# A change to a kernel

A Trainium2 kernel in Tile for eight cores. Each change is traced through the code before it is run; then its result is given, and at the end why.

## The inputs

From the reference program:

~~~python
D_MODEL = 1024
BATCH = 1
SEQ = 256
DEPTH = 2
GRID_W = 64
HEAD_DIM = 64
POOL_WIDTH = D_MODEL // 4
POOL_WINDOWS = (2, 4, 8, 16)
POOL_GROUP = POOL_WIDTH // len(POOL_WINDOWS)
RWKV_WIDTH = D_MODEL // 4
RWKV_HEADS = RWKV_WIDTH // HEAD_DIM
DECAY_LORA = 32
AAA_LORA = 32
GATE_LORA = 64
GN_EPS = 64e-5
RWKV_IN = 3 * RWKV_WIDTH + 2 * DECAY_LORA + 2 * AAA_LORA + GATE_LORA
ATTN_WIDTH = D_MODEL // 2
ATTN_HEADS = ATTN_WIDTH // HEAD_DIM
ATTN_KV_HEADS = ATTN_HEADS // 4
ATTN_KV_WIDTH = ATTN_KV_HEADS * HEAD_DIM
Q_BLOCK = 128
ROPE_THETA = 10000.0
QK_EPS = 1e-6
IN_WIDTH = POOL_WIDTH + RWKV_IN + ATTN_WIDTH + 2 * ATTN_KV_WIDTH
N_GROUPS = 4
EXPERTS_PER_GROUP = 8
N_EXPERTS = N_GROUPS * EXPERTS_PER_GROUP
TOP_K = 2
EXPERT_HIDDEN = D_MODEL // 2
MOE_BLOCK = 256
DEEPNORM_ALPHA = float((2 * DEPTH) ** 0.25)
DEEPNORM_BETA = float((8 * DEPTH) ** -0.25)
LN_EPS = 1e-5
kernel_name = "hybrid_pool_rwkv7_axialgqa_hiermoe_encoder"
~~~

The reference program's inputs, by name, type and shape, before any split over the cores:

~~~text
x: bfloat16 [1, 256, 1024]
w_in: bfloat16 [2, 1024, 1984]
mu_prev: bfloat16 [2, 960]
mu_next: bfloat16 [2, 960]
pool_w: bfloat16 [2, 4, 64, 64]
pool_scale: bfloat16 [2, 256]
rw_w0: bfloat16 [2, 2, 256]
rw_w_up: bfloat16 [2, 2, 32, 256]
rw_a0: bfloat16 [2, 2, 256]
rw_a_up: bfloat16 [2, 2, 32, 256]
rw_g_up: bfloat16 [2, 64, 256]
rw_k_k: bfloat16 [2, 256]
rw_k_a: bfloat16 [2, 256]
rw_r_k: bfloat16 [2, 4, 64]
rw_gn_g: bfloat16 [2, 256]
rw_gn_b: bfloat16 [2, 256]
q_norm: bfloat16 [2, 64]
k_norm: bfloat16 [2, 64]
w_o: bfloat16 [2, 1024, 1024]
ln1_g: bfloat16 [2, 1024]
ln1_b: bfloat16 [2, 1024]
router_group: bfloat16 [2, 1024, 4]
router_group_b: bfloat16 [2, 4]
router_expert: bfloat16 [2, 1024, 32]
router_expert_b: bfloat16 [2, 32]
exp_gate: bfloat16 [2, 32, 1024, 512]
exp_up: bfloat16 [2, 32, 1024, 512]
exp_down: bfloat16 [2, 32, 512, 1024]
ln2_g: bfloat16 [2, 1024]
ln2_b: bfloat16 [2, 1024]
~~~

## The kernel

This version passes the check below. Parts that the changes do not touch are left out, as marked.

~~~python
import math
import numpy as np
import ml_dtypes
import concourse.bass as bass
import concourse.tile as tile
from concourse import mybir
BF = mybir.dt.bfloat16
F32 = mybir.dt.float32
ACT = mybir.ActivationFunctionType
ALU = mybir.AluOpType
AX = mybir.AxisListType
GROUPS = [list(range(8))]
HEADS = ("core_b", "hbm")
L = 2
KAPPA = -math.exp(-0.5)
ALPHA = float(4 ** 0.25)
GN_EPS = 64e-5
QK_EPS = 1e-6
LN_EPS = 1e-5
CAP = 64
NPC = 20
def input_shard_spec():
    return {
        "pool_w": (None, HEADS, None, None),
        "rw_w_up": (None, None, None, HEADS),
        "rw_a_up": (None, None, None, HEADS),
        "rw_g_up": (None, None, HEADS),
        "exp_gate": (None, ("core_a", "core_b", "hbm"), None, None),
        "exp_up": (None, ("core_a", "core_b", "hbm"), None, None),
        "exp_down": (None, ("core_a", "core_b", "hbm"), None, None),
    }
def _consts():
# ... lines 33 to 43 left out
    core, corem, sel = [], [], []
# ... lines 45 to 61 left out
        st, inc = strict[:64, :64], incl[:64, :64]
# ... lines 63 to 79 left out
    core = np.stack(core).astype(ml_dtypes.bfloat16)
# ... lines 81 to 83 left out
    row, col = tt // 64, tt % 64
# ... lines 85 to 90 left out
    scan = np.tile((tt % 64 != 0).astype(float), (128, 1))
    iota = np.tile(np.arange(CAP) + 1.0, (128, 1))
# ... lines 93 to 96 left out
    cb = np.concatenate([np.eye(128), t[:, None] < t[None, :], scan[:, :128], np.tile(np.eye(64) - 1 / 64, (2, 1)), np.full((128, 64), 1 / 64), same64.astype(float)], 1).astype(ml_dtypes.bfloat16)
    return core, sel, cf, cb
def kernel(tc: tile.TileContext, ins: dict, outs: list) -> None:
    nc = tc.nc
    V, S, P, G = nc.vector, nc.scalar, nc.tensor, nc.gpsimd
# ... lines 102 to 109 left out
    vpid = nc.vector.partition_id()
    apid = nc.scalar.partition_id()
    with tc.sbuf_pool(name="sb", bufs=1) as sb, tc.sbuf_pool(name="we", bufs=10) as we, \
            tc.sbuf_pool(name="iv", bufs=6) as ivp, \
            tc.psum_pool(name="pp", bufs=4) as pp, tc.psum_pool(name="pq", bufs=2) as pq, tc.psum_pool(name="pg2", bufs=1) as pg2:
        def T(shape, dt, name, tag=None):
            return sb.tile(list(shape), dt, name=name, tag=tag or name)
        def ps(shape=(128, 512), dt=F32):
            return pp.tile(list(shape), dt, name="ps", tag="ps")
        def pt2(shape=(128, 512), dt=F32):
            return pq.tile(list(shape), dt, name="pt2", tag="pt2")
        def dma(o, i):
            nc.sync.dma_start(out=o, in_=i)
        A_ = lambda o, i: nc.scalar.dma_start(out=o, in_=i)
        Q_ = lambda o, i: nc.gpsimd.dma_start(out=o, in_=i)
# ... lines 125 to 137 left out
        def load_wi(l, ev0=None):
            wA, wB = (we.tile([128, 8, 5, 64], BF, name="wexp", tag="wexp") for _ in range(2))
            w = ins["w_in"][l].rearrange("(k p) n -> p k n", p=128)
            h, hk = pid % 4, pid // 4
            def ld(ev, o, i):
                d = nc.sync.dma_start(out=o, in_=i)
                if ev is not None:
                    after(d, ev)
# ... lines 146 to 153 left out
            def part(n, ev):
                for t, q, off in cols[3 * n:3 + 5 * n]:
                    ld(ev, t[:, :, q, :], w[:, :, bass.ds(off, 64)])
# ... lines 157 to 159 left out
        def prep_wi(l, ev0=None):
            wis[l] = load_wi(l, ev0)
# ... lines 162 to 165 left out
        for n_, (base, n, src) in enumerate((
            (0, 30, ins["mu_prev"][:, :].rearrange("l (u c) -> (l u) c", c=64)),
            (30, 30, ins["mu_next"][:, :].rearrange("l (u c) -> (l u) c", c=64)),
            (60, 16, ins["rw_w0"][:, :, :].rearrange("l d (u c) -> (l d u) c", c=64)),
            (76, 16, ins["rw_a0"][:, :, :].rearrange("l d (u c) -> (l d u) c", c=64)),
            (92, 8, ins["rw_k_k"][:, :].rearrange("l (u c) -> (l u) c", c=64)),
# ... lines 172 to 187 left out
        def load_router(l, ev=None):
            for a, b, n in ((0, 4, "router_group"), (4, 36, "router_expert")):
                d = nc.sync.dma_start(out=wrb[:, l, :, a:b], in_=ins[n][l].rearrange("(k p) n -> p k n", p=128))
                if ev is not None:
                    after(d, ev)
# ... lines 193 to 212 left out
        identf, bd64, permf = cf[:, 0:128], cf[:, 128:256], cf[:, 256:384]
# ... lines 214 to 223 left out
        mko = sel[:, L * NPC + 128:L * NPC + 192]
# ... lines 225 to 232 left out
        def load_wo(l, ev):
            wo = T([128, 8, 1024], BF, "wo")
            for h in range(2):
                d = nc.sync.dma_start(out=wo[64 * h:64 * h + 64], in_=ins["w_o"][l, 512 * h:512 * h + 512].rearrange("(i p) n -> p i n", p=64))
                if ev is not None:
                    after(d, ev)
            wos[l] = wo
        def after(d, ev):
            tc.add_manual_dep(d.ins, ev.ins.name, mybir.DependencyInfo(mybir.DependencyClass.Sync, mybir.DependencyReason.DATA), reason="pace")
        experts = [[], []]
        wds = [None, None]
        def load_experts(l, lo, hi, ev=None):
            for i in range(lo, hi):
                w, e = i % 6 // 2, 2 * (i // 6) + i % 2
                src = ins[("exp_gate", "exp_up", "exp_down")[w]][l, e].rearrange("(k p) n -> p k n", p=128)
                if i < 10:
                    t = we.tile([128, 8, 512] if w < 2 else [128, 4, 1024], BF, name="wexp", tag="wexp")
                else:
                    if i == 10:
                        wds[l] = T([128, 2, 4, 1024], BF, "wd2", "wo")
                    t = wds[l][:, i - 10]
                d = nc.sync.dma_start(out=t[:], in_=src)
                if ev is not None:
                    after(d, ev)
                experts[l].append(t)
# ... lines 258 to 267 left out
        def dv_setup(l):
            o = l * NPC
            V.tensor_tensor(dv[:, l, 0:6], par[:, o:o + 6], par[:, o + 6:o + 12], ALU.add)
            V.tensor_scalar(dv[:, l, 0:6], dv[:, l, 0:6], -1.0, 1.0, ALU.mult, ALU.add)
            V.tensor_scalar(dv[:, l, 9:11], par[:, o + 12:o + 14], -1.0, None, ALU.mult)
            V.tensor_scalar(dv[:, l, 11:12], par[:, o + 15:o + 16], -1.0, 1.0, ALU.mult, ALU.add)
            for hi in range(2):
                V.tensor_copy(dv[64 * hi:64 * hi + 64, l, 12:13], par[64 * hi:64 * hi + 64, o + 18 + hi:o + 19 + hi])
# ... lines 276 to 279 left out
        def lora_setup(l):
            for a in (0, 64):
                V.tensor_scalar(wupf[a:a + 64, l], wupb[:, l], scl(6, 0, 64), -2.0, ALU.mult, ALU.mult)
                V.tensor_scalar(aupf[a:a + 64, l], aupb[:, l], scl(6, 0, 64), None, ALU.mult)
                G.tensor_copy(gupf[a:a + 64, l], gupb[:, l])
            pw0 = ps()
            for a in (0, 64):
                P.matmul(pw0[a:a + 64, 0:1], wupf[a:a + 64, l, :], onesm[a:a + 64, 0:1], start=True, stop=True)
            V.scalar_tensor_tensor(dv[:, l, 9:10], pw0[:, 0:1], 512.0, dv[:, l, 9:10], ALU.mult, ALU.add)
# ... lines 289 to 306 left out
        def spin(n, dst, rhs, ev=None):
            for i in range(n):
                m = P.matmul(dst, identb, rhs, start=True, stop=True)
                if ev is not None and i == 0:
                    after(m, ev)
        def warm(n, ev=None):
            junk = ps()
            spin(n, junk[:, 0:256], cb[:, 0:256], ev)
        def psw(n, *shape):
            t = ps()
            spin(n, t[:, 256:512], cb[:, 0:256])
            w = 1
            for d in shape:
                w *= d
            t = t[:, 0:w]
            return t.rearrange("p (a b) -> p a b", a=shape[0]) if len(shape) > 1 else t
        def exchange(dst, src, **kw):
            with tc.collective(replica_groups=GROUPS, shared_outs=[dst], sems=1) as c:
                (recv,) = c.sems
                n = c.remote_dma_broadcast_einops(dst, src, remote_sem=recv, **kw)
                c.wait_inc(recv, n, acquire=[dst])
        def exchange2(dsts, srcs, **kw):
            with tc.collective(replica_groups=GROUPS, shared_outs=[d[:] for d in dsts], sems=2) as c:
                ns = [c.remote_dma_broadcast_einops(d[:], s_, remote_sem=q, **kw) for d, s_, q in zip(dsts, srcs, c.sems)]
                for d, n, q in zip(dsts, ns, c.sems):
                    c.wait_inc(q, n, acquire=[d[:]])
        def ln_stats(z):
            sq = T([128, 8, 32], F32, "lnsq", "pT")
            S.activation(sq[:], z[:], ACT.Square)
            zs = T([128, 2, 32], F32, "lnzs")
            V.tensor_reduce(zs[:, 0], z[:].rearrange("p k t -> p t k"), axis=AX.X, op=ALU.add)
            V.tensor_reduce(zs[:, 1], sq[:].rearrange("p k t -> p t k"), axis=AX.X, op=ALU.add)
            return zs
        def ln_rs(mean, e2, st):
            S.activation(st[:, 1], mean, ACT.Square)
            V.scalar_tensor_tensor(st[:, 1], e2, LN_EPS, st[:, 1], ALU.add, ALU.subtract)
            S.activation(st[:, 1], st[:, 1], ACT.Ln)
            S.activation(st[:, 0], st[:, 1], ACT.Exp, scale=-0.5)
        def ln_apply(l, which, z, zs, xo, xbf, nspin, ks=(0, 2, 4, 6)):
            pst = ps()
            evst = P.matmul(pst[:, 0:64], onesm[:], zs[:].rearrange("p a t -> p (a t)"), start=True, stop=True)
            if nspin:
                warm(nspin, evst)
            st = T([128, 2, 32], F32, "lnst")
            ln_rs(pst[:, 0:32], pst[:, 32:64], st)
            V.tensor_tensor(z[:], z[:], pst[:, 0:32].unsqueeze(1).to_broadcast([128, 8, 32]), ALU.subtract)
            V.tensor_tensor(z[:], z[:], st[:, 0:1, :].to_broadcast([128, 8, 32]), ALU.mult)
            g, b = lnp(2 * which, l), lnp(2 * which + 1, l)
            for k in ks:
                S.activation(xbf[:, k, :], z[:, k, :], ACT.Identity, scale=g[:, k:k + 1], bias=b[:, k:k + 1])
            G.tensor_tensor(xo[:], z[:], g.unsqueeze(2).to_broadcast([128, 8, 32]), ALU.mult)
            G.tensor_tensor(xo[:], xo[:], b.unsqueeze(2).to_broadcast([128, 8, 32]), ALU.add)
            def odd():
                for k in set(range(8)) - set(ks):
                    V.tensor_scalar(xbf[:, k, :], z[:, k, :], g[:, k:k + 1], b[:, k:k + 1], ALU.mult, ALU.add)
            return odd
        evx4 = None
        xr = None
        for l in range(L):
            wA, wB, _ = wis[l]
            o = l * NPC
            if l > 0:
                xcs = []
                for q in range(2):
                    xc_ = T([128, 8, 258], BF, f"xc{q}", "xc" if q == 0 else None)
                    G.memset(xc_[:, :, 0:258:257], 0.0)
                    for hf in range(2):
                        evx4 = (S.copy if hf else V.tensor_copy)(xc_[:, 4 * hf:4 * hf + 4, 1:257].rearrange("p k (r t) -> p r k t", r=8), xrs[q][:, :, 4 * hf:4 * hf + 4])
                    xcs.append(xc_)
                xc0, xc1 = xcs
            srcs = [xT] if l == 0 else [xc0, xc1]
            def xrhs(a, b, full=True):
                return [(k, q[:, k, a:b]) for q in srcs[:2 if full else 1] for k in range(8)]
            def proj_pass(dst, wt, slot, q, first, last):
                for k in range(8):
                    for j in range(2):
                        P.matmul(dst[64 * j:64 * j + 64, :], wt[:, k, slot, :], q[:, k, 128 * j:128 * j + 130],
                                 start=(first and k == 0), stop=(last and k == 7))
            def shift(name, u, src, tag=None):
                f = T([128, 128], F32, name, tag)
                S.activation(f[:], src[:, 1:129], ACT.Copy, scale=dv[:, l, u:u + 1])
                V.scalar_tensor_tensor(f[:], src[:, 0:128], par[:, o + u:o + u + 1], f[:], ALU.mult, ALU.add)
                V.scalar_tensor_tensor(f[:], src[:, 2:130], par[:, o + 6 + u:o + 7 + u], f[:], ALU.mult, ALU.add)
                return f
            pro = {}
            for pi, q in enumerate(srcs):
                for nm, sl_ in (("fw", 3), ("fa", 4), ("fk", 0), ("fr", 1)):
                    if pi == 0:
                        pro[nm] = ps((128, 130))
                    proj_pass(pro[nm], wA, sl_, q, pi == 0, pi == len(srcs) - 1)
                if pi == 0:
                    pro["fv"] = pt2((128, 130))
                    proj_pass(pro["fv"], wA, 2, q, True, True)
            fw, fa, fk, fr, fv = (shift(nm, u, pro[nm]) for u, nm in enumerate(("fw", "fa", "fk", "fr", "fv")))
            def sigm(dst):
                S.activation(dst, dst, ACT.Ln, bias=1.0)
                S.activation(dst, dst, ACT.Exp, scale=-1.0)
            HF = ((0, 64), (64, 128))
            th = T([128, 128], F32, "th")
            S.activation(th[:], fw[:], ACT.Exp, scale=2.0)
            sigm(th[:])
            pdb = pg2.tile([128, 2, 512], F32, name="pgr", tag="pgr")
            pd = pdb[:, 0]
            for a, b in HF:
                P.matmul(pd[a:b, 0:128], wupf[a:b, l, :], th[a:b, :], start=True, stop=True)
            sg = T([128, 3, 128], F32, "sg")
            S.activation(sg[:, 0, :], pd[:, 0:128], ACT.Exp, scale=-1.0, bias=dv[:, l, 9:10])
            sigm(sg[:, 0, :])
            pd = pdb[:, 1]
            for a, b in HF:
                P.matmul(pd[a:b, 0:128], aupf[a:b, l, :], fa[a:b, :], start=True, stop=True)
            S.activation(sg[:, 1, :], pd[:, 0:128], ACT.Exp, scale=-1.0, bias=dv[:, l, 10:11])
            sigm(sg[:, 1, :])
            s_, a_ = sg[:, 0, :], sg[:, 1, :]
            kks = par[:, o + 14:o + 15]
            sq = T([128, 128], F32, "sq")
            S.activation(sq[:], fk[:], ACT.Square, scale=kks)
            pk = ps()
            P.matmul(pk[:, 0:128], bd64, sq[:], start=True, stop=True)
            rn = T([128, 128], F32, "rn")
            V.tensor_scalar(rn[:], pk[:, 0:128], 1e-24, None, ALU.max)
            S.activation(rn[:], rn[:], ACT.Ln)
            S.activation(rn[:], rn[:], ACT.Exp, scale=-0.5)
            kk = T([128, 128], F32, "kk")
            V.scalar_tensor_tensor(kk[:], fk[:], kks, rn[:], ALU.mult, ALU.mult)
# ... lines 432 to 452 left out
            ZR = T([128, 2, 128], F32, "ZR")
# ... lines 454 to 459 left out
            def mixer():
# ... lines 461 to 467 left out
                S.activation(sqa[:], pD[:, 0:256], ACT.Square)
                pF = pt2((128, 2, 256))
                for j in range(2):
                    fs = xrhs(128 * j + 1, 128 * j + 129, False)
                    for n, (k, f) in enumerate(fs):
                        P.matmul(pF[:, j, 0:128], f, wB[:, k, 3:5, :], start=(n == 0), stop=(n == len(fs) - 1))
                vat = T([128, 2, 64], BF, "vat")
                upl = T([128, 2, 64], BF, "upl")
                S.copy(upl[:], pF[:, :, 0:64])
                S.copy(vat[:], pF[:, :, 64:128])
                qa = T([128, 2, 256], F32, "qa")
                G.tensor_tensor(qa[:, 0], qg[:], ropec, ALU.mult)
                G.tensor_tensor(qa[:, 1], qg[:], ropes, ALU.mult)
                G.memset(send[64:128, :, 1:5, :], 0.0)
                pfg = pt2((128, 130))
                proj_pass(pfg, wB, 0, srcs[0], True, True)
                fg = shift("fg", 5, pfg)
                yield
                pss = pt2()
                P.matmul(pss[:, 0:256], bd64b, sqa[:], start=True, stop=True)
                for j in range(2):
                    P.matmul(pss[:, 256 + j:257 + j], sqa[0:64, 128 * j:128 * j + 128], onesb[0:64, 0:1], start=True, stop=True)
                rsq = T([128, 256], F32, "rsq", "se")
                S.activation(rsq[64:128], pss[64:128, 0:256], ACT.Ln, scale=1.0 / 64, bias=qkeps[64:128])
                S.activation(rsq[64:128], rsq[64:128], ACT.Exp, scale=-0.5)
                rq = T([128, 2], F32, "rq")
                S.activation(rq[:], pss[:, 256:258], ACT.Ln, scale=1.0 / 64, bias=qkeps[:])
                S.activation(rq[:], rq[:], ACT.Exp, scale=-0.5)
                V.tensor_scalar(rq[:], rq[:], 0.125, None, ALU.mult)
                yield
                pE = pt2()
                P.matmul(pE[:, 0:256], identf, qa[:, 0], start=True, stop=False)
                P.matmul(pE[:, 0:256], permf, qa[:, 1], start=False, stop=True)
                att = T([128, 1024], F32, "att", "xg")
                qk = att[0:64, 512:1024].rearrange("p (j t) -> p j t", j=2)
                S.copy(qk[:, 0, :], pE[0:64, 0:256])
                V.tensor_tensor(qk[:, 1, :], pE[64:128, 0:256], rsq[64:128, :], ALU.mult)
                yield
                pdT = pt2()
                for j in range(2):
                    P.matmul(pdT[0:64, 0:256], upl[:, j, :], band[:, j, :], start=(j == 0), stop=(j == 1))
                dT = T([64, 256], BF, "dT")
                S.copy(dT[:], pdT[0:64, 0:256])
                yield
                psc = pt2((128, 2, 256))
                for j in range(2):
                    P.matmul(psc[:, j, :], qk[:, 0, 128 * j:128 * j + 128], qk[:, 1, :], start=True, stop=True)
                mx = T([128, 2], F32, "mx")
                V.reduce_max(mx[:], psc[:], AX.X)
                V.scalar_tensor_tensor(mx[:], mx[:], -1.0, rq[:], ALU.mult, ALU.mult)
                pn = T([128, 2, 256], BF, "pn")
                for j in range(2):
                    S.activation(pn[:, j, :], psc[:, j, :], ACT.Exp, scale=rq[:, j:j + 1], bias=mx[:, j:j + 1])
                yield
                ppo = pt2()
                P.matmul(ppo[0:64, 0:256], pwb[:, l, :], dT[:], start=True, stop=True)
                S.activation(send[0:64, :, 0, :], tv(ppo[0:64, 0:256]), ACT.Copy, scale=par[0:64, o + 17:o + 18])
                yield
                ppt = pt2((128, 2, 256), BF)
                for j in range(2):
                    for i in range(2):
# ... lines 529 to 532 left out
                sgg = T([128, 128], F32, "sgg")
                S.activation(sg[:, 2, :], fg[:], ACT.Exp, scale=-1.0)
                S.activation(sg[:, 2, :], sg[:, 2, :], ACT.Ln, bias=1.0)
                S.activation(sgg[:], sg[:, 2, :], ACT.Exp, scale=-1.0)
                rr = T([128, 128], F32, "rr")
                rrb = T([128, 128], F32, "rrb")
                G.tensor_scalar(rr[:], fr[:], par[:, o + 16:o + 17], None, ALU.mult)
                G.tensor_tensor(rrb[:], rr[:], kh[:], ALU.mult)
                yield
                plo = pt2()
                pl, po = plo[:, 0:256], plo[:, 256:512]
                for i in range(2):
# ... lines 545 to 571 left out
            pgr = pg2.tile([128, 2, 8, 64], F32, name="pgr", tag="pgr")
            ck = lambda c: (64 * (c // 2), 64 * (c % 2))
            def gram(which):
                for c in (0, 2, 1, 3):
                    r_, a = ck(c)
                    j = c // 2
                    cl = slice(a, a + 64)
                    rw = slice(r_, r_ + 64)
                    if which == 0:
                        P.matmul(pgr[a:a + 64, j, 1:3, :], nB[rw, cl], ZR[rw, :, cl], start=True, stop=True)
                        P.matmul(pgr[a:a + 64, j, 0, :], ZR[rw, 0, cl], nB[rw, cl], start=True, stop=True)
                    else:
                        P.matmul(pgr[a:a + 64, j, 3:5, :], Kt[rw, cl], ZR[rw, :, cl], start=True, stop=True)
            def IV(w=2):
                return ivp.tile([128, 2, w, 64], F32, name="iv", tag="iv")
            def mmj(dst, lh, rh):
                for a, b in HF:
                    P.matmul(dst[a:b], lh[a:b], rh[a:b], start=True, stop=True)
            gram(0)
            NN = IV()
            Ot = T([128, 2, 64], F32, "Ot")
            A = T([128, 2, 3, 64], F32, "A")
            I1 = T([128, 2, 64], F32, "I1")
            for j in range(2):
                V.tensor_tensor(NN[:, j], pgr[:, j, 0:2, :], mkd, ALU.mult)
            ptk = ps((128, 4, 128))
            for i, src in enumerate((Kt[:], fv[:], nB[:], ZR[:, 0, :])):
                P.transpose(ptk[:, i, :], src, identf)
            tok = T([128, 4, 2, 64], F32, "tok")
            S.copy(tok[:], ptk[:].rearrange("p i (j c) -> p i j c", j=2))
            tK, tV, tB, tZ = (tok[:, i] for i in range(4))
            PP, P4 = IV(), IV(1)
            Y1, X1 = T([128, 2, 64], F32, "Y1"), T([128, 2, 64], F32, "X1")
            for j in range(2):
                p = ps((128, 2, 64))
                mmj(p[:, 0], NN[:, j, 1], NN[:, j, 0])
                mmj(p[:, 1], NN[:, j, 0], NN[:, j, 1])
                G.tensor_tensor(I1[:, j], NN[:, j, 1], ident2[:], ALU.add)
                S.copy(PP[:, j], p[:])
            step()
            for j in range(2):
                V.tensor_tensor(Ot[:, j], pgr[:, j, 0, :], mko, ALU.mult)
            gram(1)
            for j in range(2):
                p = ps((128, 64))
                mmj(p, PP[:, j, 1], PP[:, j, 0])
                S.copy(P4[:, j, 0], p[:])
                p = ps((128, 64))
                mmj(p, PP[:, j, 0], I1[:, j])
                V.tensor_tensor(Y1[:, j], p[:], I1[:, j], ALU.add)
            step()
            RHS = T([128, 2, 2, 64], F32, "RHS")
            G.tensor_copy(RHS[:, :, 0, :], tZ)
            for j in range(2):
                V.tensor_tensor(A[:, j], pgr[:, j, 2:5, :], mka, ALU.mult)
            for j in range(2):
                p = ps((128, 64))
# ... lines 629 to 631 left out
            for j in range(2):
                mmj(p[:, j], A[:, j, 1], tV[:, j])
            S.copy(RHS[:, :, 1, :], p[:])
            step()
            EE, E2 = IV(), IV()
            Ys = [T([128, 2, 128], F32, f"Y{i}") for i in ("a", "b")]
            for j in range(2):
                p = ps((128, 2, 64))
                mmj(p[:, 0], Ot[:, j], X1[:, j])
                mmj(p[:, 1], X1[:, j], Ot[:, j])
                S.copy(EE[:, j], p[:])
                p = ps((128, 128))
                mmj(p, X1[:, j], RHS[:, j].rearrange("p a c -> p (a c)"))
                V.tensor_copy(Ys[0][:, j], p[:])
            for j in range(2):
                p = ps((128, 2, 64))
                mmj(p[:, 0], EE[:, j, 1], EE[:, j, 0])
                mmj(p[:, 1], EE[:, j, 0], EE[:, j, 1])
                S.copy(E2[:, j], p[:])
                p = ps((128, 128))
                mmj(p, EE[:, j, 0], Ys[0][:, j])
                V.tensor_tensor(Ys[1][:, j], p[:], Ys[0][:, j], ALU.add)
            step()
            E4 = IV(1)
            for j in range(2):
                p = ps((128, 64))
                mmj(p, E2[:, j, 1], E2[:, j, 0])
                S.copy(E4[:, j, 0], p[:])
                p = ps((128, 128))
                mmj(p, E2[:, j, 0], Ys[1][:, j])
                V.tensor_tensor(Ys[0][:, j], p[:], Ys[1][:, j], ALU.add)
            step()
            PQ = Ys[1]
            for j in range(2):
                p = ps((128, 128))
                mmj(p, E4[:, j, 0], Ys[0][:, j])
                V.tensor_tensor(PQ[:, j], p[:], Ys[0][:, j], ALU.add)
            step()
            pmn = pg2.tile([128, 2, 512], F32, name="pgr", tag="pgr")
            for j in range(2):
                pr_ = [(a, b, pmn[0:64, a // 64, 128 * j:128 * j + 64], pmn[0:64, a // 64, 128 * j + 64:128 * j + 128]) for a, b in HF]
                for a, b, m_, n_ in pr_:
                    P.matmul(m_, identf[a:b, a:b], identf[a:b, a:b], start=True, stop=False)
                for a, b, m_, n_ in pr_:
                    P.matmul(m_, PQ[a:b, j, 0:64], tB[a:b, j, :], start=False, stop=True)
                for a, b, m_, n_ in pr_:
                    P.matmul(n_, tK[a:b, j, :], tV[a:b, j, :], start=True, stop=False)
                for a, b, m_, n_ in pr_:
                    P.matmul(n_, tB[a:b, j, :], PQ[a:b, j, 64:128], start=False, stop=True)
            hh = T([64, 8], F32, "hh")
            G.tensor_copy(hh[:, 0:2], hT[0:64, :])
            G.tensor_copy(hh[:, 2:4], hT[64:128, :])
            for i in range(4):
                G.tensor_copy(hh[:, 4 + i:5 + i], hh[:, 3 - i:4 - i])
            Dn = T([64, 4], F32, "Dn")
            V.tensor_tensor(Dn[:, 0:3], hh[:, bass.ds((vpid // 4) * 4, 3)], hh[:, bass.ds((vpid // 4) * 4 + 1, 3)], ALU.add)
            S.activation(Dn[:, 0:3], Dn[:, 0:3], ACT.Exp, scale=KAPPA)
            pmf = pmn[0:64].rearrange("p a t -> p (a t)")
            step()
            fo, ro = (0, 512, 128, 640), (640, 128, 512, 0)
            of = lambda n, r, e: pmf[:, bass.ds((r // 4) * (ro[n] - fo[n]) + (fo[n] + e), 64)]
            ND = T([64, 3, 64], F32, "ND")
            MN = T([64, 3, 64], F32, "MN")
            for n in range(3):
                V.tensor_scalar(ND[:, n, :], of(n, vpid, 64), Dn[:, n:n + 1], None, ALU.mult)
                if n:
                    S.copy(MN[:, n, :], of(n, apid, 0))
            step()
            S0 = T([128, 4, 64], F32, "S0")
            cn = lambda n, r: n + (r // 4) * (3 - 2 * n)
            St = ND[:, 0, :]
            V.memset(S0[:, bass.ds(cn(0, vpid), 1), :], 0.0)
            for n in range(1, 4):
                if n > 1:
                    pst = ps()
                    P.matmul(pst[0:64, 0:64], MN[:, n - 1, :], St, start=True, stop=True)
                    st_ = T([64, 64], F32, f"st{n}")
                    V.scalar_tensor_tensor(st_[:], pst[0:64, 0:64], Dn[:, n - 1:n], ND[:, n - 1, :], ALU.mult, ALU.add)
                    St = st_[:]
                V.tensor_copy(S0[0:64, bass.ds(cn(n, vpid), 1), :], St.unsqueeze(1))
                S.copy(S0[64:128, bass.ds(cn(n, apid), 1), :], St.unsqueeze(1))
            step()
            pr2 = [ps(), ps()]
            for j in range(2):
                for a, b in HF:
                    P.matmul(pr2[a // 64][64 * j:64 * j + 64, 0:64], PQ[a:b, j, 0:64], A[a:b, j, 0, :], start=True, stop=True)
            R2 = T([128, 128], F32, "R2")
            for i in range(2):
                V.tensor_tensor(R2[:, 64 * i:64 * i + 64], pr2[i][:, 0:64], ZR[:, 1, 64 * i:64 * i + 64], ALU.add)
            py1 = [ps(), ps()]
            for j in range(2):
                for a, b in HF:
                    P.matmul(py1[a // 64][64 * j:64 * j + 64, 0:64], tV[a:b, j, :], A[a:b, j, 2, :], start=True, stop=False)
                for a, b in HF:
                    P.matmul(py1[a // 64][64 * j:64 * j + 64, 0:64], PQ[a:b, j, 64:128], A[a:b, j, 0, :], start=False, stop=True)
            for j in range(2):
                for i in range(2):
                    (V.tensor_copy if i else S.copy)(send[0:64, 4 * j + 2 * i:4 * j + 2 * i + 2, 1, :], tv(py1[i][64 * j:64 * j + 64, 0:64]))
            step()
            py2 = [ps(), ps()]
            for a in (0, 64):
                for j in range(2):
                    r_ = 64 * j
                    P.matmul(py2[j][r_:r_ + 64, a:a + 64], S0[r_:r_ + 64, 2 * j + a // 64, :], R2[r_:r_ + 64, a:a + 64], start=True, stop=True)
            for j, (a, b) in enumerate(HF):
                (S.copy if j else V.tensor_copy)(send[0:64, 4 * j:4 * j + 4, 4, :], tv(py2[j][a:b, 0:128]))
            load_experts(l, 0, 2, evx4)
            load_wo(l, evx4)
            load_experts(l, 2, 5 + l, evx4)
            step()
            yr = T([128, 8, 5, 32], BF, "yrecv")
            exchange(yr[:], send[:], rearrange="R p S q t -> S p R q t")
            if l == 0:
                router_setup(0)
            pgn = ps((64, 4, 32))
            for n in range(4):
                evx1 = P.matmul(pgn[:], cmat, yr[0:64, 4 * (n // 2):4 * (n // 2) + 4, 1 + 3 * (n % 2), :], start=(n == 0), stop=(n == 3))
            load_experts(l, 5 + l, 8 + l, evx1)
            if l + 1 < L:
# ... lines 751 to 753 left out
            gg = T([64, 4, 32], F32, "gg")
            G.tensor_tensor(gg[:], yr[0:64, 0:4, 3, :], gnp(0, l).unsqueeze(2).to_broadcast([64, 4, 32]), ALU.mult)
            V.tensor_tensor(bo[:], bo[:], gnp(1, l).unsqueeze(2).to_broadcast([64, 4, 32]), ALU.add)
            V.tensor_tensor(bo[:], bo[:], yr[0:64, 0:4, 3, :], ALU.mult)
            gsq = T([64, 4, 32], BF, "gsq")
# ... lines 759 to 762 left out
            S.activation(gs[:], pgv[:], ACT.Ln, bias=gneps[0:64])
            S.activation(gs[:], gs[:], ACT.Exp, scale=-0.5)
            V.tensor_tensor(gg[:], gg[:], pgn[:], ALU.mult)
            V.tensor_tensor(gg[:], gg[:], gs[:], ALU.mult)
            V.tensor_tensor(yr[0:64, 4:8, 0, :], gg[:], bo[:], ALU.add)
            z = T([128, 8, 32], F32, "z")
            for hf in range(2):
                pz = ps((128, 8, 32))
                for jb in range(8):
                    for i in range(4 * hf, 4 * hf + 4):
                        P.matmul(pz[:, jb, :], wos[l][:, i, 128 * jb:128 * jb + 128], yr[:, i, 0, :], start=(i % 4 == 0), stop=(i % 4 == 3))
                if hf == 0:
                    V.scalar_tensor_tensor(z[:], xown[:], ALPHA, pz[:], ALU.mult, ALU.add)
                else:
                    V.tensor_tensor(z[:], z[:], pz[:], ALU.add)
            zs = ln_stats(z)
            prt = pt2((32, 40))
            for k in range(8):
                P.matmul(prt[:, 0:36], z[:, k, :], wrg[:, l, k, :], start=(k == 0), stop=(k == 7))
            pts = pt2((32, 2))
            for q in range(2):
                P.matmul(pts[:, q:q + 1], zs[:, q, :], onesm[:, 0:1], start=True, stop=True)
            x1 = T([128, 8, 32], F32, "x1")
            x1b = T([128, 8, 32], BF, "x1b")
            tst = T([32, 3, 1], F32, "tst")
            ln_rs(pts[:, 0:1], pts[:, 1:2], tst)
            V.scalar_tensor_tensor(tst[:, 2], pts[:, 0:1], -1.0, tst[:, 0], ALU.mult, ALU.mult)
            x1_odd = ln_apply(l, 0, z, zs, x1, x1b, 20)
            lg = T([32, 36], F32, "lg")
            V.scalar_tensor_tensor(lg[:], rcs[:, l, :], tst[:, 2], rbb_[:, l, :], ALU.mult, ALU.add)
            V.scalar_tensor_tensor(lg[:], prt[:, 0:36], tst[:, 0], lg[:], ALU.mult, ALU.add)
            gm = T([32, 4], F32, "gm")
            V.reduce_max(gm[:, 0:1], lg[:, 0:4], AX.X)
            oh = T([32, 4], F32, "oh")
            V.tensor_scalar(oh[:], lg[:, 0:4], gm[:, 0:1], -1e30, ALU.is_lt, ALU.mult)
            dd = T([32, 36], F32, "dd")
            x1_odd()
            V.tensor_scalar(dd[:, 0:4], lg[:, 0:4], gm[:, 0:1], None, ALU.subtract)
            em = T([32, 32], F32, "em")
            V.tensor_tensor(em[:].rearrange("p (g e) -> p g e", e=8), lg[:, 4:36].rearrange("p (g e) -> p g e", e=8),
                            oh[:].unsqueeze(2).to_broadcast([32, 4, 8]), ALU.add)
            t8 = T([32, 8], F32, "t8")
            V.max(t8[:], em[:])
            V.tensor_scalar(dd[:, 4:36], em[:], t8[:, 0:1], None, ALU.subtract)
            S.activation(dd[:], dd[:], ACT.Exp)
            ex = T([32, 32], F32, "ex")
            V.scalar_tensor_tensor(ex[:], em[:], t8[:, 1:2], dd[:, 4:36], ALU.is_ge, ALU.mult, accum_out=gm[:, 1:2])
# ... lines 810 to 816 left out
            V.tensor_tensor(xgt[:, 32:64], ex[:], xgt[:, 0:32], ALU.subtract)
            for hf in range(2):
                pxt = pt2((32, 512), BF)
                for k in range(4):
                    P.transpose(pxt[:, 128 * k:128 * k + 128], x1b[:, 4 * hf + k, :], identb)
                evxs = (V.tensor_copy if hf else S.copy)(xs[:, 512 * hf:512 * hf + 512], pxt[:])
            warm(10, evxs)
            xg = T([128, 2, 1024], BF, "xg")
            ggt = T([128, 2, 64], BF, "ggt")
            exchange2([xg, ggt], [xs[:], xgt[:]], repeat="R (j t) f -> S (R t) j f", sizes={"j": 2})
            gt = T([128, 2, 4], F32, "gt")
            evx2 = V.tensor_tensor(gt[:], ggt[:, :, bass.ds(vpid * 4, 4)], ggt[:, :, bass.ds(vpid * 4 + 32, 4)], ALU.add)
            load_experts(l, 8 + l, 12, evx2)
            mkf = T([128, 2, 4], F32, "mkf")
            V.tensor_scalar(mkf[:], gt[:], 0.0, None, ALU.is_gt)
            mkb = T([128, 2, 4], BF, "mkb")
            V.tensor_copy(mkb[:], mkf[:])
            ppos = ps((128, 3, 4))
            P.matmul(ppos[:, 0, :], ltb, mkb[:, 0, :], start=True, stop=True)
            P.matmul(ppos[:, 1, :], ltb, mkb[:, 1, :], start=True, stop=False)
            P.matmul(ppos[:, 1, :], onesb, mkb[:, 0, :], start=False, stop=True)
            for j in range(2):
                evpp = P.matmul(ppos[:, 2, :], onesb[:], mkb[:, j, :], start=(j == 0), stop=(j == 1))
            warm(5, evpp)
            pos = T([128, 2, 4], F32, "pos")
            V.scalar_tensor_tensor(pos[:], ppos[:, 0:2], 1.0, mkf[:], ALU.add, ALU.mult)
            se = T([128, 2, 4, CAP], BF, "se")
            seg = T([128, 2, 4, CAP], BF, "seg")
            for h in range(2):
                V.tensor_tensor(se[:, :, 2 * h:2 * h + 2, :], iota1.unsqueeze(1).unsqueeze(1).to_broadcast([128, 2, 2, CAP]),
                                pos[:, :, 2 * h:2 * h + 2].unsqueeze(3).to_broadcast([128, 2, 2, CAP]), ALU.is_equal)
            cnt = T([128, 1], F32, "cnt")
            V.reduce_max(cnt[:], ppos[:, 2, :], AX.X)
            cnti = T([1, 1], mybir.dt.int32, "cnti")
            V.tensor_copy(cnti[:], cnt[0:1])
# ... lines 852 to 854 left out
            for h in range(2):
                for kq in range(2):
                    px = ps((128, 4, 128))
                    for q in range(4):
                        k = 4 * kq + q
                        for j in range(2):
                            P.matmul(px[:, q, :], xg[:, j, 128 * k:128 * k + 128],
                                     se[:, j, 2 * h:2 * h + 2, :].rearrange("p e c -> p (e c)"), start=(j == 0), stop=(j == 1))
                    evxl = (S.copy if kq else V.tensor_copy)(xsel[:, h, 4 * kq:4 * kq + 4, :], px[:])
            ysl = xy[:, 1].rearrange("p (s c) -> p s c", s=2)
            hTs = []
            for h in range(2):
                bk = [(ps if h else pt2)((128, 512))[:] for m in range(2)]
                bk = [t.rearrange("p (q b c) -> p q b c", q=2, b=4) for t in bk]
                for m in range(2):
# ... lines 870 to 893 left out
            for st in range(2):
                if st == 0:
                    phx = pg2.tile([128, 2, 512], F32, name="pgr", tag="pgr")
# ... lines 897 to 973 left out
            z3 = T([128, 8, 32], F32, "z")
            V.scalar_tensor_tensor(z3[:], x1[:], ALPHA, pmm[:], ALU.mult, ALU.add)
            x2 = T([128, 8, 32], F32, "xown")
            x2s = T([128, 2, 8, 32], BF, "x2s")
            ln_apply(l, 1, z3, ln_stats(z3), x2, x2s[:, 0], 20 if l + 1 < L else 0, (0, 2, 4))()
            if l + 1 < L:
                xown = x2
                evlo = V.tensor_tensor(x2s[:, 1], x2[:], x2s[:, 0], ALU.subtract)
                warm(10, evlo)
                xrs = [T([128, 8, 8, 32], BF, f"xr{q}") for q in range(2)]
                exchange2(xrs, [x2s[:, 0], x2s[:, 1]], repeat="R p k t -> S p R k t")
            else:
                xots, xalls = [], []
                xall = T([32, 2, 8, 512], BF, "xall", "wo")
                xot = T([32, 2, 512], BF, "xot", "xs")
                for hf in range(2):
                    pot = ps((32, 512), BF)
                    for k in range(4):
                        P.transpose(pot[:, 128 * k:128 * k + 128], x2s[:, 0, 4 * hf + k, :], identb)
                    (V.tensor_copy if hf else S.copy)(xot[:, hf], pot[:])
                exchange2([xall[:, 0], xall[:, 1]], [xot[:, 0], xot[:, 1]], repeat="R p f -> S p R f")
                for hf in range(2):
                    nc.sync.dma_start(out=out[0, :, 512 * hf:512 * hf + 512].rearrange("(r p) f -> p r f", p=32), in_=xall[:, hf])
~~~

## The check

Each version is built for the chip and then run in the instruction-level simulator with its race detector on. The run must end, and the outputs must be finite and agree with the reference within bounds. A version can fail by a data race, a semaphore race, a deadlock, NaN or inf, wrong values, a read of memory that it has not written, or a refusal by the build. The simulator fills memory that was never written with NaN and refuses most reads of bytes that still belong to an earlier tile. Tile gives a tile its slot at its first write; tiles of one tag take their slots in the order in which the code first writes them, while other ready work may be reordered; a deadlock over slots is found when the kernel is built. The race detector takes semaphore waits and drains, with what follows from them, as order. Queue order serves between TensorE's matmuls and transposes, except in the row-tile case below; on another engine it does not order a compute instruction's write after an earlier compute instruction's read, whatever the distance. It also counts as data races, when nothing orders them, two engines on one PSUM bank and 32-partition quadrant, reads included; two matmuls from different row tiles of one tiling mode into one bank and quadrant; and two Pool instructions in which different Q7 cores both read or both write the same 16 partitions, the cores being counted from each operand's start partition. A wait on an engine's compute instruction covers its earlier compute instructions. Most reads of SBUF or PSUM bytes last written under another tensor's name are refused, padding included.

## Change 1, to the kernel above

~~~diff
--- before.py
+++ after.py
@@ -371,7 +371,7 @@
                     xc_ = T([128, 8, 258], BF, f"xc{q}", "xc" if q == 0 else None)
                     G.memset(xc_[:, :, 0:258:257], 0.0)
                     for hf in range(2):
-                        evx4 = (S.copy if hf else V.tensor_copy)(xc_[:, 4 * hf:4 * hf + 4, 1:257].rearrange("p k (r t) -> p r k t", r=8), xrs[q][:, :, 4 * hf:4 * hf + 4])
+                        evx4 = V.tensor_copy(xc_[:, 4 * hf:4 * hf + 4, 1:257].rearrange("p k (r t) -> p r k t", r=8), xrs[q][:, :, 4 * hf:4 * hf + 4])
                     xcs.append(xc_)
                 xc0, xc1 = xcs
             srcs = [xT] if l == 0 else [xc0, xc1]
@@ -394,9 +394,8 @@
                     if pi == 0:
                         pro[nm] = ps((128, 130))
                     proj_pass(pro[nm], wA, sl_, q, pi == 0, pi == len(srcs) - 1)
-                if pi == 0:
-                    pro["fv"] = pt2((128, 130))
-                    proj_pass(pro["fv"], wA, 2, q, True, True)
+            pro["fv"] = pt2((128, 130))
+            proj_pass(pro["fv"], wA, 2, srcs[0], True, True)
             fw, fa, fk, fr, fv = (shift(nm, u, pro[nm]) for u, nm in enumerate(("fw", "fa", "fk", "fr", "fv")))
             def sigm(dst):
                 S.activation(dst, dst, ACT.Ln, bias=1.0)
@@ -496,12 +495,11 @@
                 V.tensor_scalar(rq[:], rq[:], 0.125, None, ALU.mult)
                 yield
                 pE = pt2()
-                P.matmul(pE[:, 0:256], identf, qa[:, 0], start=True, stop=False)
-                P.matmul(pE[:, 0:256], permf, qa[:, 1], start=False, stop=True)
+                P.matmul(pE[:, 0:256], permf, qa[:, 1], start=True, stop=True)
                 att = T([128, 1024], F32, "att", "xg")
-                qk = att[0:64, 512:1024].rearrange("p (j t) -> p j t", j=2)
-                S.copy(qk[:, 0, :], pE[0:64, 0:256])
-                V.tensor_tensor(qk[:, 1, :], pE[64:128, 0:256], rsq[64:128, :], ALU.mult)
+                qk = att[:, 512:1024].rearrange("p (j t) -> p j t", j=2)
+                V.tensor_tensor(qk[:, 0, :], pE[:, 0:256], qa[:, 0], ALU.add)
+                V.tensor_tensor(qk[0:64, 1, :], qk[64:128, 0, :], rsq[64:128, :], ALU.mult)
                 yield
                 pdT = pt2()
                 for j in range(2):
@@ -511,7 +509,7 @@
                 yield
                 psc = pt2((128, 2, 256))
                 for j in range(2):
-                    P.matmul(psc[:, j, :], qk[:, 0, 128 * j:128 * j + 128], qk[:, 1, :], start=True, stop=True)
+                    P.matmul(psc[:, j, :], qk[0:64, 0, 128 * j:128 * j + 128], qk[0:64, 1, :], start=True, stop=True)
                 mx = T([128, 2], F32, "mx")
                 V.reduce_max(mx[:], psc[:], AX.X)
                 V.scalar_tensor_tensor(mx[:], mx[:], -1.0, rq[:], ALU.mult, ALU.mult)
@@ -610,7 +608,7 @@
                 S.copy(PP[:, j], p[:])
             step()
             for j in range(2):
-                V.tensor_tensor(Ot[:, j], pgr[:, j, 0, :], mko, ALU.mult)
+                evot = V.tensor_tensor(Ot[:, j], pgr[:, j, 0, :], mko, ALU.mult)
             gram(1)
             for j in range(2):
                 p = ps((128, 64))
@@ -661,33 +659,41 @@
                 mmj(p, E2[:, j, 0], Ys[1][:, j])
                 V.tensor_tensor(Ys[0][:, j], p[:], Ys[1][:, j], ALU.add)
             step()
+            pmn = pg2.tile([128, 2, 512], F32, name="pgr", tag="pgr")
+            mn = [(j, a, b, pmn[0:64, a // 64, 128 * j:128 * j + 64], pmn[0:64, a // 64, 128 * j + 64:128 * j + 128]) for j in range(2) for a, b in HF]
+            for j, a, b, m_, n_ in mn:
+                P.matmul(m_, identf[a:b, a:b], identf[a:b, a:b], start=(j == 0), stop=False)
+            for j, a, b, m_, n_ in mn:
+                P.matmul(n_, tK[a:b, j, :], tV[a:b, j, :], start=False, stop=False)
+            hh = T([64, 8], F32, "hh")
+            hi0 = G.tensor_copy(hh[:, 0:2], hT[0:64, :])
+            G.tensor_copy(hh[:, 2:4], hT[64:128, :])
+            for i in range(4):
+                G.tensor_copy(hh[:, 4 + i:5 + i], hh[:, 3 - i:4 - i])
+            after(hi0, evot)
+            Dn = T([64, 4], F32, "Dn")
+            V.tensor_tensor(Dn[:, 0:3], hh[:, bass.ds((vpid // 4) * 4, 3)], hh[:, bass.ds((vpid // 4) * 4 + 1, 3)], ALU.add)
+            S.activation(Dn[:, 0:3], Dn[:, 0:3], ACT.Exp, scale=KAPPA)
             PQ = Ys[1]
             for j in range(2):
                 p = ps((128, 128))
                 mmj(p, E4[:, j, 0], Ys[0][:, j])
                 V.tensor_tensor(PQ[:, j], p[:], Ys[0][:, j], ALU.add)
             step()
-            pmn = pg2.tile([128, 2, 512], F32, name="pgr", tag="pgr")
-            for j in range(2):
-                pr_ = [(a, b, pmn[0:64, a // 64, 128 * j:128 * j + 64], pmn[0:64, a // 64, 128 * j + 64:128 * j + 128]) for a, b in HF]
-                for a, b, m_, n_ in pr_:
-                    P.matmul(m_, identf[a:b, a:b], identf[a:b, a:b], start=True, stop=False)
-                for a, b, m_, n_ in pr_:
-                    P.matmul(m_, PQ[a:b, j, 0:64], tB[a:b, j, :], start=False, stop=True)
-                for a, b, m_, n_ in pr_:
-                    P.matmul(n_, tK[a:b, j, :], tV[a:b, j, :], start=True, stop=False)
-                for a, b, m_, n_ in pr_:
-                    P.matmul(n_, tB[a:b, j, :], PQ[a:b, j, 64:128], start=False, stop=True)
-            hh = T([64, 8], F32, "hh")
-            G.tensor_copy(hh[:, 0:2], hT[0:64, :])
-            G.tensor_copy(hh[:, 2:4], hT[64:128, :])
-            for i in range(4):
-                G.tensor_copy(hh[:, 4 + i:5 + i], hh[:, 3 - i:4 - i])
-            Dn = T([64, 4], F32, "Dn")
-            V.tensor_tensor(Dn[:, 0:3], hh[:, bass.ds((vpid // 4) * 4, 3)], hh[:, bass.ds((vpid // 4) * 4 + 1, 3)], ALU.add)
-            S.activation(Dn[:, 0:3], Dn[:, 0:3], ACT.Exp, scale=KAPPA)
+            for j, a, b, m_, n_ in mn:
+                P.matmul(m_, PQ[a:b, j, 0:64], tB[a:b, j, :], start=False, stop=False)
+                P.matmul(n_, tB[a:b, j, :], PQ[a:b, j, 64:128], start=False, stop=(j == 1))
+            pr2 = ps()
+            for j in range(2):
+                for a, b in HF:
+                    P.matmul(pr2[64 * j:64 * j + 64, a:a + 64], PQ[a:b, j, 0:64], A[a:b, j, 0, :], start=True, stop=True)
+            py1 = [ps(), ps()]
+            for j in range(2):
+                for a, b in HF:
+                    P.matmul(py1[a // 64][64 * j:64 * j + 64, 0:64], tV[a:b, j, :], A[a:b, j, 2, :], start=True, stop=False)
+                for a, b in HF:
+                    P.matmul(py1[a // 64][64 * j:64 * j + 64, 0:64], PQ[a:b, j, 64:128], A[a:b, j, 0, :], start=False, stop=True)
             pmf = pmn[0:64].rearrange("p a t -> p (a t)")
-            step()
             fo, ro = (0, 512, 128, 640), (640, 128, 512, 0)
             of = lambda n, r, e: pmf[:, bass.ds((r // 4) * (ro[n] - fo[n]) + (fo[n] + e), 64)]
             ND = T([64, 3, 64], F32, "ND")
@@ -696,38 +702,22 @@
                 V.tensor_scalar(ND[:, n, :], of(n, vpid, 64), Dn[:, n:n + 1], None, ALU.mult)
                 if n:
                     S.copy(MN[:, n, :], of(n, apid, 0))
-            step()
             S0 = T([128, 4, 64], F32, "S0")
             cn = lambda n, r: n + (r // 4) * (3 - 2 * n)
-            St = ND[:, 0, :]
+            R2 = T([128, 128], F32, "R2")
             V.memset(S0[:, bass.ds(cn(0, vpid), 1), :], 0.0)
-            for n in range(1, 4):
-                if n > 1:
-                    pst = ps()
-                    P.matmul(pst[0:64, 0:64], MN[:, n - 1, :], St, start=True, stop=True)
-                    st_ = T([64, 64], F32, f"st{n}")
-                    V.scalar_tensor_tensor(st_[:], pst[0:64, 0:64], Dn[:, n - 1:n], ND[:, n - 1, :], ALU.mult, ALU.add)
-                    St = st_[:]
-                V.tensor_copy(S0[0:64, bass.ds(cn(n, vpid), 1), :], St.unsqueeze(1))
-                S.copy(S0[64:128, bass.ds(cn(n, apid), 1), :], St.unsqueeze(1))
-            step()
-            pr2 = [ps(), ps()]
-            for j in range(2):
-                for a, b in HF:
-                    P.matmul(pr2[a // 64][64 * j:64 * j + 64, 0:64], PQ[a:b, j, 0:64], A[a:b, j, 0, :], start=True, stop=True)
-            R2 = T([128, 128], F32, "R2")
-            for i in range(2):
-                V.tensor_tensor(R2[:, 64 * i:64 * i + 64], pr2[i][:, 0:64], ZR[:, 1, 64 * i:64 * i + 64], ALU.add)
-            py1 = [ps(), ps()]
-            for j in range(2):
-                for a, b in HF:
-                    P.matmul(py1[a // 64][64 * j:64 * j + 64, 0:64], tV[a:b, j, :], A[a:b, j, 2, :], start=True, stop=False)
-                for a, b in HF:
-                    P.matmul(py1[a // 64][64 * j:64 * j + 64, 0:64], PQ[a:b, j, 64:128], A[a:b, j, 0, :], start=False, stop=True)
-            for j in range(2):
-                for i in range(2):
-                    (V.tensor_copy if i else S.copy)(send[0:64, 4 * j + 2 * i:4 * j + 2 * i + 2, 1, :], tv(py1[i][64 * j:64 * j + 64, 0:64]))
-            step()
+            St = [ND[:, 0, :]]
+            for n in range(2, 4):
+                pst = ps()
+                P.matmul(pst[0:64, 0:64], MN[:, n - 1, :], St[-1], start=True, stop=True)
+                st_ = T([64, 64], F32, f"st{n}")
+                V.scalar_tensor_tensor(st_[:], pst[0:64, 0:64], Dn[:, n - 1:n], ND[:, n - 1, :], ALU.mult, ALU.add)
+                St.append(st_[:])
+                if n == 2:
+                    V.tensor_tensor(R2[:], pr2[:, 0:128], ZR[:, 1, :], ALU.add)
+            for n in (1, 2, 3):
+                V.tensor_copy(S0[0:64, bass.ds(cn(n, vpid), 1), :], St[n - 1].unsqueeze(1))
+                S.copy(S0[64:128, bass.ds(cn(n, apid), 1), :], St[n - 1].unsqueeze(1))
             py2 = [ps(), ps()]
             for a in (0, 64):
                 for j in range(2):
@@ -735,10 +725,14 @@
                     P.matmul(py2[j][r_:r_ + 64, a:a + 64], S0[r_:r_ + 64, 2 * j + a // 64, :], R2[r_:r_ + 64, a:a + 64], start=True, stop=True)
             for j, (a, b) in enumerate(HF):
                 (S.copy if j else V.tensor_copy)(send[0:64, 4 * j:4 * j + 4, 4, :], tv(py2[j][a:b, 0:128]))
+            for j in range(2):
+                for i in range(2):
+                    (V.tensor_copy if i else S.copy)(send[0:64, 4 * j + 2 * i:4 * j + 2 * i + 2, 1, :], tv(py1[i][64 * j:64 * j + 64, 0:64]))
+            for _ in mix:
+                pass
             load_experts(l, 0, 2, evx4)
             load_wo(l, evx4)
             load_experts(l, 2, 5 + l, evx4)
-            step()
             yr = T([128, 8, 5, 32], BF, "yrecv")
             exchange(yr[:], send[:], rearrange="R p S q t -> S p R q t")
             if l == 0:
@@ -787,7 +781,7 @@
             tst = T([32, 3, 1], F32, "tst")
             ln_rs(pts[:, 0:1], pts[:, 1:2], tst)
             V.scalar_tensor_tensor(tst[:, 2], pts[:, 0:1], -1.0, tst[:, 0], ALU.mult, ALU.mult)
-            x1_odd = ln_apply(l, 0, z, zs, x1, x1b, 20)
+            x1_odd = ln_apply(l, 0, z, zs, x1, x1b, 12)
             lg = T([32, 36], F32, "lg")
             V.scalar_tensor_tensor(lg[:], rcs[:, l, :], tst[:, 2], rbb_[:, l, :], ALU.mult, ALU.add)
             V.scalar_tensor_tensor(lg[:], prt[:, 0:36], tst[:, 0], lg[:], ALU.mult, ALU.add)
@@ -827,10 +821,8 @@
             gt = T([128, 2, 4], F32, "gt")
             evx2 = V.tensor_tensor(gt[:], ggt[:, :, bass.ds(vpid * 4, 4)], ggt[:, :, bass.ds(vpid * 4 + 32, 4)], ALU.add)
             load_experts(l, 8 + l, 12, evx2)
-            mkf = T([128, 2, 4], F32, "mkf")
-            V.tensor_scalar(mkf[:], gt[:], 0.0, None, ALU.is_gt)
             mkb = T([128, 2, 4], BF, "mkb")
-            V.tensor_copy(mkb[:], mkf[:])
+            V.tensor_scalar(mkb[:], ggt[:, :, bass.ds(vpid * 4, 4)], 0.0, None, ALU.is_gt)
             ppos = ps((128, 3, 4))
             P.matmul(ppos[:, 0, :], ltb, mkb[:, 0, :], start=True, stop=True)
             P.matmul(ppos[:, 1, :], ltb, mkb[:, 1, :], start=True, stop=False)
@@ -839,7 +831,7 @@
                 evpp = P.matmul(ppos[:, 2, :], onesb[:], mkb[:, j, :], start=(j == 0), stop=(j == 1))
             warm(5, evpp)
             pos = T([128, 2, 4], F32, "pos")
-            V.scalar_tensor_tensor(pos[:], ppos[:, 0:2], 1.0, mkf[:], ALU.add, ALU.mult)
+            V.scalar_tensor_tensor(pos[:], ppos[:, 0:2], 1.0, mkb[:], ALU.add, ALU.mult)
             se = T([128, 2, 4, CAP], BF, "se")
             seg = T([128, 2, 4, CAP], BF, "seg")
             for h in range(2):
@@ -990,7 +982,7 @@
                     pot = ps((32, 512), BF)
                     for k in range(4):
                         P.transpose(pot[:, 128 * k:128 * k + 128], x2s[:, 0, 4 * hf + k, :], identb)
-                    (V.tensor_copy if hf else S.copy)(xot[:, hf], pot[:])
+                    (S.copy if hf else V.tensor_copy)(xot[:, hf], pot[:])
                 exchange2([xall[:, 0], xall[:, 1]], [xot[:, 0], xot[:, 1]], repeat="R p f -> S p R f")
                 for hf in range(2):
                     nc.sync.dma_start(out=out[0, :, 512 * hf:512 * hf + 512].rearrange("(r p) f -> p r f", p=32), in_=xall[:, hf])
~~~

### Trace

1. The diff, hunk by hunk.
 - xc copies: both halves of `xc_` now come from VectorE.
 - `fv`: the `pt2` tile and its pass move behind the fw/fa/fk/fr passes, with `srcs[0]`.
 - pE: one matmul with `permf`, VectorE adds `qa[:, 0]`; `qk` becomes a 128-partition view of `att` (tag "xg").
 - psc: operands sliced to partitions 0:64.
 - `evot` names the last Ot multiply.
 - pmn (tag "pgr"), `hh` and `Dn` move before PQ; the start flags change; `after(hi0, evot)` is new.
 - pr2 becomes a single `ps()` bank; pr2 and py1 move before the ND reads.
 - The state chain uses a list `St`; the S0 copies follow it; R2 is one add over 128 columns.
 - The py1 copies into `send` move behind py2; `for _ in mix` drains the mixer; several `step()` calls go.
 - `ln_apply` spins 12 instead of 20.
 - `mkf` goes; `mkb` comes straight from `ggt`.
 - The final `xot` copies swap engines.

2. xc copies. `evx4` is the q=1, hf=1 copy on VectorE, as before. Each half writes columns 1:257, and the GpSimd memset writes columns 0 and 257. The reads are xrs tiles filled by `exchange2`. The only later use of `evx4` is as a pacing edge. This closes.

3. fv. At l=0 and l=1 the old pass ran only at pi=0, with q = srcs[0]. The new `proj_pass(pro["fv"], wA, 2, srcs[0], True, True)` runs k=0..7 for j=0,1 with start at k=0 and stop at k=7. The two j outputs sit at partitions 0:64 and 64:128 with full K=128, so they are column tiles in different quadrants. The values are equal to before.

4. pE. The old result was qa0 + permf.T·qa1. The new one is pE[:, 0:256] plus qa[:, 0]. One input is in PSUM and one in SBUF, legal for VectorE. Then `qk[0:64, 1, :]` takes `qk[64:128, 0, :]` times `rsq[64:128, :]`: both SBUF inputs start at partition 64 and so share a quadrant, and `qk[64:128, 0]` was just written by the add. psc reads `qk[0:64, 0]` and `qk[0:64, 1]`, both written. Rows 64:128 of qk[:, 1] are unwritten but no printed line reads them; part of mixer is left out.

5. pmn start flags. Could dropping `start=True` add to stale data? The tile is two banks, selected by a//64. With j=0, a=0: m_ is bank 0, columns 0:64, start=True, which clears the bits of bank 0 on partitions 0:64. With j=0, a=64: bank 1, the same. With j=1, start=False on columns 128:192: bits clear, so it overwrites. The n_ products on columns 64:128 and 192:256 also find clear bits and overwrite. Later `PQ`/`tB` products add to the set bits. TensorE instructions stay in program order on each region, so the sums are right. The Trainium skill's PSUM page allows exactly this, one first_mm per bank and quadrant with disjoint columns.

6. pmn row tiles. a=0 uses rows 0:64 and writes only bank 0; a=64 uses rows 64:128 and writes only bank 1. No bank receives both row tiles. The slot of tag "pgr" has one buffer; its previous tile's last reads are the `A[:, j]` multiplies over `pgr[:, j, 2:5, :]`, written earlier in the code, so the wait can be met.

7. hh and Dn. `hi0` depends on `evot`, a VectorE multiply that does not depend on hh, so there is no cycle. The writes of hh[:, 4:8] read hh[:, 3-i] from columns 0:4, written by the two preceding copies. Dn reads the columns written.

8. pr2. The new lines are `pr2 = ps()` and
 `P.matmul(pr2[64 * j:64 * j + 64, a:a + 64], PQ[a:b, j, 0:64], A[a:b, j, 0, :], start=True, stop=True)`.
 By hand:
 - j=0, a=0: operands on partitions 0:64, row tile 0; output partitions 0:64, columns 0:64.
 - j=0, a=64: operands on partitions 64:128, row tile 64; output partitions 0:64, columns 64:128.
 - j=1, a=0: row tile 0; output partitions 64:128, columns 0:64.
 - j=1, a=64: row tile 64; output partitions 64:128, columns 64:128.
 `ps()` is 512 fp32 columns, one 2 KiB bank. So trips one and two are both K=64, M=64, one tiling mode, from different row tiles into one bank and quadrants 0 and 1. Trips three and four do the same in quadrants 2 and 3. Before, `pr2[a // 64]` sent each row tile to its own bank.

9. Does anything order trips one and two? Both read `PQ[:, 0]` and `A[:, 0]`, made by VectorE before either. Neither reads the other's output, and no other engine consumes the first result before the second: the sole reader, `V.tensor_tensor(R2[:], pr2[:, 0:128], ...)`, follows all four. A wait on PQ or A covers nothing about the first matmul's completion. The Trainium skill's PSUM page says two TensorE writes from different row tiles of one mode into one bank and quadrant collide, with software responsible for keeping them apart; queue order does not serve here. Disjoint columns do not help, since the conflict is by bank. The suspicion stands.
 As to bits, trip two's start clears trip one's bits but keeps its data, and neither accumulates afterwards, so the values themselves would be right.

10. py1. `py1[a // 64]` keeps row tile 0 in one bank and row tile 64 in the other; its two-matmul groups use column tiles by j in different quadrants. Sound.

11. ps slots, four. Live after py1: pr2, py1[0], py1[1]. The n=2 `pst` takes the fourth. The n=3 `pst` can follow the release of pr2 by R2 or of the first pst by st2. py2 needs two slots, and the slots of pr2 and both psts are free by then, while py1 keeps its two until the send copies. A free pool suffices.

12. State chain. n=2: MN[:, 1], St=[ND0], gives st2. n=3: MN[:, 2], st2, gives st3. S0 slots n=1,2,3 receive St[0], St[1], St[2], as before; the memset fills cn(0). The upper partitions go by ScalarE and the lower by VectorE. S0 is fully written before py2.

13. py2 and send. py2[j] receives only row tile 64*j. The send rows 0:64 at index 1 and index 4 are disjoint, and the mixer is drained before `exchange`. Its left-out tail cannot be traced here.

14. mkb. `gt` was the sum of the high and low parts of a weight; the high bf16 part is positive exactly when the weight is, barring underflow. The fp32 `mkf` values 0 and 1 are exact in bf16. `pos` takes one PSUM and one SBUF input, legal. The printed lines show no further use of `mkf`.

15. Spins and xot. Fewer warm matmuls change only a junk tile. The swapped copies still put each `pot` on one engine.

16. Forecast. Slots, accumulation flags and values all hold in the printed lines. The pr2 bank is written by row tiles 0 and 64 back to back with no wait, in both layers, on every schedule. That should be reported as a data race, ahead of the merely unseen parts.

Verdict before the run: it fails with a data race (chance of passing: 4 in 100).

### Result

The version failed with a data race.

~~~text
concourse.bass_interp.WorkerRaceCondition: Worker process crashed during simulation: 1 (exit code 1), 2 (exit code 1), 3 (exit code 1), 4 (exit code 1), 5 (exit code 1), 6 (exit code 1), 7 (exit code 1), 8 (exit code 1)
Worker 1 raised bass_rust.PsumBankConflict: PSUM bank conflict (core 0): PE WRITE(ps_676) and the earlier PE WRITE(ps_676) both use PSUM bank 3, partitions 0-31, and nothing orders them: the earlier instruction is PE instruction #399 and engine PE is only synchronized with PE instructions through #382. PSUM collision: two Tensor Engine matmuls from different row tiles (stationary operands at SBUF partitions 0 and 64, tiling mode 64x64) write the same PSUM bank quadrant (partitions 0-63 and 0-63) without ordering. The PE array runs different row tiles of one tiling mode concurrently; on trn2 th [cut]
Prior Instruction I-677 :  PE Matmult out=[dt.float32@ps_676_set:[[512, 64], [1, 64]]] in=[dt.float32@A_471_set:[[384, 64], [1, 64]], dt.float32@Yb_564_set:[[256, 64], [1, 64]]] start_tensor_calc=True stop_tensor_calc=True tile_size=(64, 64) tile_position=(0, 0)  layer=timed_kernel
Current Instruction I-678 :  PE Matmult out=[dt.float32@ps_676_set+64:[[512, 64], [1, 64]]] in=[dt.float32@A_471_set+24576:[[384, 64], [1, 64]], dt.float32@Yb_564_set+16384:[[256, 64], [1, 64]]] start_tensor_calc=True stop_tensor_calc=True tile_size=(64, 64) tile_position=(64, 0)  layer=timed_kernel
Prior Instruction Traceback:
File "kernel.py", line 689, in kernel
P.matmul(pr2[64 * j:64 * j + 64, a:a + 64], PQ[a:b, j, 0:64], A[a:b, j, 0, :], start=True, stop=True)
Current Instruction Traceback:
File "kernel.py", line 689, in kernel
~~~

## Trying a fix

Steps 8 and 9 found this fault. `I-677` and `I-678` on line 689 are trips one and two into `ps_676`; PE instruction #399 came first and PE is synchronized only through #382. The repair must give each row tile its own bank.

~~~diff
--- before.py
+++ after.py
@@ -684,8 +684,8 @@
                 P.matmul(m_, PQ[a:b, j, 0:64], tB[a:b, j, :], start=False, stop=False)
                 P.matmul(n_, tB[a:b, j, :], PQ[a:b, j, 64:128], start=False, stop=(j == 1))
-            pr2 = ps()
+            pr2 = [ps(), ps()]
             for j in range(2):
                 for a, b in HF:
-                    P.matmul(pr2[64 * j:64 * j + 64, a:a + 64], PQ[a:b, j, 0:64], A[a:b, j, 0, :], start=True, stop=True)
+                    P.matmul(pr2[a // 64][64 * j:64 * j + 64, 0:64], PQ[a:b, j, 0:64], A[a:b, j, 0, :], start=True, stop=True)
             py1 = [ps(), ps()]
             for j in range(2):
@@ -706,4 +706,6 @@
             cn = lambda n, r: n + (r // 4) * (3 - 2 * n)
             R2 = T([128, 128], F32, "R2")
+            for i in range(2):
+                V.tensor_tensor(R2[:, 64 * i:64 * i + 64], pr2[i][:, 0:64], ZR[:, 1, 64 * i:64 * i + 64], ALU.add)
             V.memset(S0[:, bass.ds(cn(0, vpid), 1), :], 0.0)
             St = [ND[:, 0, :]]
@@ -714,6 +716,4 @@
                 V.scalar_tensor_tensor(st_[:], pst[0:64, 0:64], Dn[:, n - 1:n], ND[:, n - 1, :], ALU.mult, ALU.add)
                 St.append(st_[:])
-                if n == 2:
-                    V.tensor_tensor(R2[:], pr2[:, 0:128], ZR[:, 1, :], ALU.add)
             for n in (1, 2, 3):
                 V.tensor_copy(S0[0:64, bass.ds(cn(n, vpid), 1), :], St[n - 1].unsqueeze(1))
~~~

Each `pr2` bank now receives one row tile, so the reported pair disappears. The new risk is slots: two `pr2` and two `py1` tiles fill all four `ps` slots. Both R2 adds therefore stand before the first `pst`, freeing two slots for the `pst` tiles and then for `py2`. A second fault in the reordered `pmn` group or the left-out end of the mixer could still show, but the printed lines give no sign of one. Chance of passing: 84 in 100.

The patched version passed the check.

The pass confirms the `pr2` cause: the patch cures the fault in the simulator and was not run on a chip. It gives up the single `pr2` bank, the one 128-column R2 add and that add's place behind `st2`; the first `pst` now waits for a slot that an R2 add frees. The sentence that the repair must give each row tile its own bank is too strict: a real wait between the matmuls of the two row tiles would also order them.

## Why change 1 failed

The rule is in the message and in the Trainium skill's PSUM page: different row tiles of one tiling mode may not write one bank and quadrant unordered. Before the change, `pr2[a // 64]` gave each row tile its own bank.

A chip would be harmed too: that page reports this collision as error 1004 at four or more fp32 columns per matmul, and each write here has 64.

The trace in hindsight. The forecast was right, and steps 8 and 9 decided it. Step 2 is false where it says that `evx4` is on VectorE "as before": with hf=1 the old line chose `S.copy`, so the last copy ran on ScalarE and the change moved it to VectorE; this has no part in the failure. Step 9's "the values themselves would be right" holds only as far as the written bits go; such a collision gives silently wrong sums at one or two columns, so the data cannot be taken as right. Step 14 rested on left-out lines: what fills `xgt[:, 0:32]` is not printed. Step 13 left the mixer's tail untraced. The patched version keeps the pmn flags, `mkb`, the state chain's list and the moved `fv`, so those doubts are settled for this check.

To carry over. When PSUM tiles that were split by row tile are merged into one bank, list for each matmul the operands' start partition and the output's bank and quadrants. Two row tiles of one tiling mode need separate banks, separate quadrants, or a real wait or an explicit drain between them, however disjoint their columns.
